# Start-up order of layer 0's input transposes, gain transpose and first weight splits across the tensor, scalar and vector engines

A Trainium2 kernel in raw Bass, reviewed for correctness before it was run.

## The reference

~~~python
import jax, jax.numpy as jnp
from jax import lax
import numpy as np
D_MODEL = 2048
BATCH = 1
SEQ = 256
DEPTH = 2
MIX_WIDTH = D_MODEL
HEAD_DIM = 128
ATTN_WIDTH = MIX_WIDTH // 2
N_HEADS = ATTN_WIDTH // HEAD_DIM
POOL_WIDTH = MIX_WIDTH - ATTN_WIDTH
POOL_WINDOWS = (2, 4, 8, 16)
N_POOL_GROUPS = len(POOL_WINDOWS)
POOL_GROUP = POOL_WIDTH // N_POOL_GROUPS
IN_WIDTH = 3 * ATTN_WIDTH + POOL_WIDTH
DILATED_CONFIGS = ((128, 1), (512, 4), (2048, 16))
Q_BLOCK = 64
ROPE_DIM = HEAD_DIM // 4
ROPE_THETA = 500000.0
D_FF = 4 * D_MODEL
EPS = 1e-6
NEG_BIG = -1e30
kernel_name = "hybrid_dilated_attn_multiscale_pool_encoder"
def rms_norm(x, g):
    xf = x.astype(jnp.float32)
    y = xf * lax.rsqrt(jnp.mean(xf * xf, axis=-1, keepdims=True) + EPS)
    return (y * g.astype(jnp.float32)).astype(x.dtype)
def partial_rope(x, positions):
    half = ROPE_DIM // 2
    inv_freq = jnp.power(ROPE_THETA, -jnp.arange(0, ROPE_DIM, 2, dtype=jnp.float32) / ROPE_DIM)
    ang = positions.astype(jnp.float32)[..., None] * inv_freq
    cos = jnp.cos(ang)[:, :, None, :]
    sin = jnp.sin(ang)[:, :, None, :]
    xr = x[..., :ROPE_DIM].astype(jnp.float32)
    x1, x2 = xr[..., :half], xr[..., half:]
    rot = jnp.concatenate([x1 * cos - x2 * sin, x2 * cos + x1 * sin], axis=-1)
    return jnp.concatenate([rot.astype(x.dtype), x[..., ROPE_DIM:]], axis=-1)
def dilated_window_attention(q, k, v, window, dilation):
    B, S, H, Dh = q.shape
    half = window // (2 * dilation)
    L = S // dilation
    nb = -(-L // Q_BLOCK)
    Lp = nb * Q_BLOCK
    kw = Q_BLOCK + 2 * half
    def to_sub(t):
        t = t.reshape(B, L, dilation, H, Dh).transpose(0, 2, 3, 1, 4)
        return jnp.pad(t, ((0, 0), (0, 0), (0, 0), (0, Lp - L), (0, 0)))
    qs, ks, vs = to_sub(q), to_sub(k), to_sub(v)
    qb = qs.reshape(B, dilation, H, nb, Q_BLOCK, Dh) * (Dh ** -0.5)
    pad = ((0, 0), (0, 0), (0, 0), (half, half), (0, 0))
    idx = jnp.arange(nb)[:, None] * Q_BLOCK + jnp.arange(kw)[None, :]
    kb = jnp.take(jnp.pad(ks, pad), idx, axis=3)
    vb = jnp.take(jnp.pad(vs, pad), idx, axis=3)
    s = jnp.einsum('brhnqd,brhnkd->brhnqk', qb, kb).astype(jnp.float32)
    key_pos = idx - half
    q_pos = jnp.arange(nb)[:, None] * Q_BLOCK + jnp.arange(Q_BLOCK)[None, :]
    rel = key_pos[:, None, :] - q_pos[:, :, None]
    valid = (jnp.abs(rel) <= half) & (key_pos[:, None, :] >= 0) & (key_pos[:, None, :] < L)
    s = jnp.where(valid, s, NEG_BIG)
    m = jnp.max(s, axis=-1, keepdims=True)
    p = jnp.exp(s - m)
    den = jnp.sum(p, axis=-1, keepdims=True)
    o = jnp.einsum('brhnqk,brhnkd->brhnqd', p.astype(vb.dtype), vb).astype(jnp.float32) / den
    lse = (m + jnp.log(den))[..., 0]
    o = o.reshape(B, dilation, H, Lp, Dh)[:, :, :, :L].transpose(0, 3, 1, 2, 4).reshape(B, S, H, Dh)
    lse = lse.reshape(B, dilation, H, Lp)[:, :, :, :L].transpose(0, 3, 1, 2).reshape(B, S, H)
    return o, lse
def dilated_mixture_attention(q, k, v):
    outs, lses = [], []
    for window, dilation in DILATED_CONFIGS:
        o, lse = dilated_window_attention(q, k, v, window, dilation)
        outs.append(o)
        lses.append(lse)
    w = jax.nn.softmax(jnp.stack(lses, axis=0), axis=0)
    out = jnp.sum(w[..., None] * jnp.stack(outs, axis=0), axis=0)
    return out.astype(q.dtype)
def multiscale_pool(u, w_pool, pool_scale):
    B, S, _ = u.shape
    uf = u.reshape(B, S, N_POOL_GROUPS, POOL_GROUP).astype(jnp.float32)
    c = jnp.pad(jnp.cumsum(uf, axis=1), ((0, 0), (1, 0), (0, 0), (0, 0)))
    pos = jnp.arange(S)
    outs = []
    for g, win in enumerate(POOL_WINDOWS):
        lo = jnp.clip(pos - win // 2, 0, S)
        hi = jnp.clip(pos + win // 2, 0, S)
        cnt = (hi - lo).astype(jnp.float32)[None, :, None]
        mean = (c[:, hi, g] - c[:, lo, g]) / cnt
        outs.append(mean - uf[:, :, g])
    pooled = jnp.stack(outs, axis=2).astype(u.dtype)
    y = jnp.einsum('bsgc,gcd->bsgd', pooled, w_pool)
    return y.reshape(B, S, POOL_WIDTH) * pool_scale
def hybrid_layer(x, positions, g_mix_pre, w_in, g_attn_out, w_pool, pool_scale, g_pool_out,
                 w_out, g_mix_post, g_ffn_pre, w_up, w_down, g_ffn_post):
    B, S, _ = x.shape
    h = rms_norm(x, g_mix_pre)
    proj = h @ w_in
    q = proj[..., :ATTN_WIDTH].reshape(B, S, N_HEADS, HEAD_DIM)
    k = proj[..., ATTN_WIDTH:2 * ATTN_WIDTH].reshape(B, S, N_HEADS, HEAD_DIM)
    v = proj[..., 2 * ATTN_WIDTH:3 * ATTN_WIDTH].reshape(B, S, N_HEADS, HEAD_DIM)
    u = proj[..., 3 * ATTN_WIDTH:]
    q = partial_rope(q, positions)
    k = partial_rope(k, positions)
    attn = dilated_mixture_attention(q, k, v).reshape(B, S, ATTN_WIDTH)
    pool = multiscale_pool(u, w_pool, pool_scale)
    mixed = jnp.concatenate([rms_norm(attn, g_attn_out), rms_norm(pool, g_pool_out)], axis=-1) @ w_out
    x = x + rms_norm(mixed, g_mix_post)
    f = jnp.square(jax.nn.relu(rms_norm(x, g_ffn_pre) @ w_up)) @ w_down
    return x + rms_norm(f, g_ffn_post)
def setup_inputs(seed: int = 0) -> dict:
    key = jax.random.key(seed)
    ks = jax.random.split(key, 16)
    f32 = jnp.float32
    def gain(k, n):
        return 1.0 + 0.05 * jax.random.normal(k, (DEPTH, n), f32)
    x = jax.random.normal(ks[0], (BATCH, SEQ, D_MODEL), f32)
    positions = jnp.broadcast_to(jnp.arange(SEQ, dtype=jnp.int32), (BATCH, SEQ))
    return {
        "x": x,
        "positions": positions,
        "g_mix_pre": gain(ks[1], D_MODEL),
        "w_in": jax.random.normal(ks[2], (DEPTH, D_MODEL, IN_WIDTH), f32) * D_MODEL ** -0.5,
        "g_attn_out": gain(ks[3], ATTN_WIDTH),
        "w_pool": jax.random.normal(ks[4], (DEPTH, N_POOL_GROUPS, POOL_GROUP, POOL_GROUP), f32) * POOL_GROUP ** -0.5,
        "pool_scale": 1.0 + 0.1 * jax.random.normal(ks[5], (DEPTH, POOL_WIDTH), f32),
        "g_pool_out": gain(ks[6], POOL_WIDTH),
        "w_out": jax.random.normal(ks[7], (DEPTH, MIX_WIDTH, D_MODEL), f32) * MIX_WIDTH ** -0.5,
        "g_mix_post": gain(ks[8], D_MODEL),
        "g_ffn_pre": gain(ks[9], D_MODEL),
        "w_up": jax.random.normal(ks[10], (DEPTH, D_MODEL, D_FF), f32) * D_MODEL ** -0.5,
        "w_down": jax.random.normal(ks[11], (DEPTH, D_FF, D_MODEL), f32) * D_FF ** -0.5,
        "g_ffn_post": gain(ks[12], D_MODEL),
    }
def reference(x, positions, g_mix_pre, w_in, g_attn_out, w_pool, pool_scale, g_pool_out,
              w_out, g_mix_post, g_ffn_pre, w_up, w_down, g_ffn_post):
    for l in range(DEPTH):
        x = hybrid_layer(x, positions, g_mix_pre[l], w_in[l], g_attn_out[l], w_pool[l],
                         pool_scale[l], g_pool_out[l], w_out[l], g_mix_post[l], g_ffn_pre[l],
                         w_up[l], w_down[l], g_ffn_post[l])
    return x
_drawn_inputs = setup_inputs
def setup_inputs(seed=0):
    import zlib
    import numpy as np
    out = dict(_drawn_inputs(seed))
    spreads = {}
    factors = {}
    for name, (base, spread) in spreads.items():
        noise = np.random.default_rng([zlib.crc32(name.encode()), seed]).standard_normal(out[name].shape)
        drawn = base * np.exp(spread * noise) if base else spread * noise
        out[name] = __import__('jax').numpy.asarray(drawn.astype(out[name].dtype))
    for name, factor in factors.items():
        out[name] = (out[name] * factor).astype(out[name].dtype)
    return out
~~~

## The kernel before

This version passed the check below.

Parts that the change does not touch are left out, as marked.

~~~python
import numpy as np
import concourse.bass as bass
from concourse import mybir
F32 = mybir.dt.float32
F32R = mybir.dt.float32r
I32 = mybir.dt.int32
ALU = mybir.AluOpType
ACT = mybir.ActivationFunctionType
AX = mybir.AxisListType
P = 128
D = 2048
SEQ = 256
DEPTH = 2
T = SEQ // P
HALF_W = D // 2
HEADS = HALF_W // 128
WINDOWS = (2, 4, 8, 16)
GROUP = HALF_W // len(WINDOWS)
D_FF = 4 * D
ROPE = 32
THETA = 500000.0
EPS = 1e-6
NEG_BIG = -1e30
CH = 512
KT = D // P
PAIRS = 4
FF_GROUPS = D_FF // D
UNITS_A = 8
CHUNKS = D // CH
HU_B1 = 2 * UNITS_A
HU_B2 = HU_B1 + CHUNKS
HU_F = HU_B2 + CHUNKS
HU_GROUP = 4 * CHUNKS
HU_LAYER = HU_F + FF_GROUPS * HU_GROUP
PAIRS_LAYER = PAIRS * HU_LAYER
ACC_B1 = UNITS_A
ACC_B2 = ACC_B1 + CHUNKS
ACC_F = ACC_B2 + CHUNKS
ACC_LAYER = ACC_F + FF_GROUPS * 2 * CHUNKS
TB_Y = 4
TB_QK = 6
TB_H2 = 14
TB_F = 18
TB_LAYER = TB_F + FF_GROUPS * CHUNKS
XG_Y = 8
XG_O = 12
XG_H2 = 16
XG_LAYER = 24
SQ_Y = 8
SQ_B2 = 10
SQ_H2 = 18
SQ_F = 26
SQ_LAYER = 34
RS_X1, RS_P, RS_A, RS_POST1, RS_X2, RS_POST2 = 0, 2, 3, 4, 6, 8
RS_LAYER = 10
COL_X1, COL_P, COL_A, COL_POST1, COL_X2, COL_POST2 = 0, 2, 4, 6, 8, 10
G_MIX, G_FFN, G_ATTN, G_POOL, G_LAYER = 0, 16, 32, 40, 48
Y_ORDER = [(0, 0), (1, 0), (0, 1), (1, 1)]
# ... lines 59 to 62 left out
BAND = P + max(WINDOWS) // 2
BAND_AT = SEQ - BAND
RING = 2 * PAIRS
RAW = PAIRS
XG_SLOTS = 2
T_INIT = 2 * CHUNKS
# ... lines 69 to 71 left out
def build(nc, x_in, positions, g_mix_pre, w_in, g_attn_out, w_pool, pool_scale, g_pool_out,
# ... lines 73 to 86 left out
    w_lo = own("w_lo", [P, RING, 2 * CH], F32R)
    r_h = region(2 * 4 * KT * SEQ)
    h_hi = at("h_hi", [P, KT, SEQ], F32R, r_h)
    h_lo = at("h_lo", [P, KT, SEQ], F32R, r_h + 4 * KT * SEQ)
    qk_t = at("qk_t", [P, 2, 2 * SEQ], F32, r_h)
    probs = at("probs", [P, 2, T, SEQ], F32, r_h + 4096)
    probs_t = at("probs_t", [P, 2, T, SEQ], F32, r_h + 8192)
    o_sq = at("o_sq", [P, 2 * SEQ], F32, r_h + 12288)
    o_sqsum = at("o_sqsum", [P, 2 * SEQ], F32, r_h + 14336)
    r_f = region(2 * 4 * KT * SEQ)
    f_hi = at("f_hi", [P, KT, SEQ], F32R, r_f)
    f_lo = at("f_lo", [P, KT, SEQ], F32R, r_f + 4 * KT * SEQ)
    w_pool_s = at("w_pool_s", [P, len(WINDOWS) * 2, GROUP], F32, r_f)
    scale_row = at("scale_row", [P, HALF_W], F32, r_f + 4 * KT * SEQ)
    r_acc = region(4 * T * D)
    acc = at("acc", [P, T, D], F32, r_acc)
# ... lines 103 to 115 left out
    rope_tmp = at("rope_tmp", [P, 4, 4, 4, ROPE // 2], F32, r_xg)
    ident = own("ident", [P, P])
    bias = own("bias", [P, T, SEQ])
    band = own("band", [P, len(WINDOWS), T, BAND])
    rows_mix = at("rows_mix", [2 * KT, P], F32, r_f)
    rows_rest = at("rows_rest", [4 * KT, P], F32, r_f + 4 * P)
    gains_d = own("gains_d", [P, 2, DEPTH + 1, KT])
    gains_half = own("gains_half", [P, 2, DEPTH + 1, KT // 2])
    gain = own("gain", [P, G_LAYER])
    cos_t = own("cos_t", [P, T, ROPE // 2])
# ... lines 126 to 142 left out
    acc_bank = [nc.alloc_psum_tensor(f"acc_bank{t}", [P, CH], F32) for t in range(T)]
    t_bank = [nc.alloc_psum_tensor(f"t_bank{n}", [P, CH], F32) for n in range(2)]
    s_bank = [nc.alloc_psum_tensor(f"s_bank{n}", [P, CH], F32) for n in range(2)]
    o_bank = nc.alloc_psum_tensor("o_bank", [P, CH], F32)
    ssa_bank = nc.alloc_psum_tensor("ssa_bank", [P, CH], F32)
    sem = nc.alloc_semaphore
    gains_loaded, pos_loaded = sem("gains_loaded"), sem("pos_loaded")
    rest_loaded, ones_made, warm_done = sem("rest_loaded"), sem("ones_made"), sem("warm_done")
    x_loaded = [sem(f"x_loaded{n}") for n in range(3)]
    raw_loaded = [sem(f"raw_loaded{p}") for p in range(RAW)]
# ... lines 153 to 164 left out
    relu_done, f_ready, fhi_made, flo_made = (sem("relu_done"), sem("f_ready"), sem("fhi_made"),
                                              sem("flo_made"))
    setup_done, gains_turned, gains_ready, gain_ready = (sem("setup_done"), sem("gains_turned"),
                                                         sem("gains_ready"), sem("gain_ready"))
    ident_made, table_step, band_ready, bias_ready = (sem("ident_made"), sem("table_step"),
# ... lines 170 to 190 left out
    with nc.Block() as block:
# ... lines 192 to 246 left out
        def _(pe):
            def pair(t, p, hu, half, hi, lo, k0, bank, first, last, result):
# ... lines 249 to 261 left out
                    mm = pe.matmul(bank[:, :], xl, wh, start=False, stop=end and k == 1)
                if t == 1:
                    mm.then_inc(w_used, 1)
                elif end:
                    mm.then_inc(acc_done, 1)
            def unit(hu, result, hi, lo, before=None):
                for n in range(4):
                    t, half = n // 2, n % 2
                    for p in range(PAIRS):
                        if before is not None:
                            before(n, p)
                        pair(t, p, hu + half, half, hi, lo, 8 * half, acc_bank[t],
                             half == 0, half == 1, result)
            def h_turns(l, h, which):
                for i in which:
                    t, c = i // CHUNKS, i % CHUNKS
                    pe.wait_ge(x_ready, l * 16 + 8 * h + i + 1)
                    if i >= 2:
                        pe.wait_ge(xg_ready, l * XG_LAYER + (0, XG_H2)[h] + i - 1)
                    for j in range(4):
                        tr = pe.transpose(t_bank[i % 2][:, h_cols(j)],
                                          x[:, t, c * CH + j * P:c * CH + (j + 1) * P],
                                          ident[:, :])
                    tr.then_inc(tb_done[i % 2], 1)
            def h_first_unit(l, h):
                def before(n, p):
                    if (n, p) == (1, 1):
                        h_turns(l, h, (4, 5))
                    if (n, p) == (2, 1):
                        h_turns(l, h, (6, 7))
                    if p % 2 == 0:
                        pe.wait_ge(st_lo, XG_SLOTS + l * XG_LAYER + (0, XG_H2)[h]
                                   + 2 * n + p // 2 + 1)
                return before
            pe.sem_inc(w_used, RING)
            for n in range(2):
                pe.sem_inc(acc_free[n], 1)
            pe.wait_ge(ident_made, 2)
            pe.wait_ge(gains_loaded, 16)
            pe.transpose(s_bank[0][:, 0:2 * KT], rows_mix[:, :], ident[0:2 * KT, 0:2 * KT]
                         ).then_inc(gains_turned, 1)
            h_turns(0, 0, (0, 1))
            pe.wait_ge(rest_loaded, 16 * 3)
            pe.transpose(s_bank[1][:, 0:4 * KT], rows_rest[:, :], ident[0:4 * KT, 0:4 * KT]
                         ).then_inc(gains_turned, 1)
            h_turns(0, 0, (2, 3))
            with pe.Fori(0, DEPTH) as l:
                hu0 = l * HU_LAYER
                a0 = l * ACC_LAYER
                xg0 = XG_SLOTS + l * XG_LAYER
                unit(hu0, a0, h_hi, h_lo, h_first_unit(l, 0))
                with pe.Fori(1, 6) as u:
                    unit(hu0 + u * 2, a0 + u, h_hi, h_lo)
                def pooled(g):
                    if g >= 2:
                        pe.wait_ge(pooled_ready, l * 4 + g - 1)
                    for ct in range(2):
                        ch = g * GROUP + ct * P
                        src = [proj[:, ch // CH, t, ch % CH:ch % CH + P] for t in range(T)]
                        dst = s_bank[g % 2]
                        o = ct * SEQ
                        pe.matmul(dst[:, o:o + BAND_AT], src[0], band[:, g, 0, 0:BAND_AT],
                                  start=True, stop=True)
                        pe.matmul(dst[:, o + BAND:o + SEQ], src[1], band[:, g, 1, BAND - BAND_AT:BAND],
                                  start=True, stop=True)
                        pe.matmul(dst[:, o + BAND_AT:o + BAND], src[0], band[:, g, 0, BAND_AT:BAND],
                                  start=True, stop=False)
                        mm = pe.matmul(dst[:, o + BAND_AT:o + BAND], src[1],
                                       band[:, g, 1, 0:BAND - BAND_AT], start=False, stop=True)
                    mm.then_inc(pooled_done, 1)
                def pool_out(g):
                    pe.wait_ge(pooled_ready, l * 4 + g + 1)
                    if g < 2:
                        pe.wait_ge(pooled_ready, l * 4 + g + 3)
                    else:
                        pe.wait_ge(y_ready, l * 4 + g - 1)
                    for t in range(T):
                        for ct in range(2):
                            mm = pe.matmul(s_bank[g % 2][:, t * GROUP:(t + 1) * GROUP],
                                           pooled_t[:, 2 * g + ct, h_cols(t)],
                                           w_pool_s[:, 2 * g + ct, :], start=ct == 0, stop=ct == 1)
                    mm.then_inc(y_done, 1)
                def y_turn(i):
                    t, c = Y_ORDER[i]
                    pe.wait_ge(y_ready, l * 4 + 2 * c + 2)
                    if i >= 2:
                        pe.wait_ge(xg_ready, l * XG_LAYER + XG_Y + i - 1)
                    for j in range(4):
                        tr = pe.transpose(t_bank[i % 2][:, h_cols(j)],
                                          y[:, c, t, h_cols(j)], ident[:, :])
                    tr.then_inc(tb_done[i % 2], 1)
                def turn_qk(c):
                    if c == 0:
                        pe.wait_ge(rope_step, l * 12 + 12)
                    for e in range(2):
# ... lines 357 to 361 left out
                        for n, first_unit in enumerate((2, 4)):
                            for t in range(T):
                                tr = pe.transpose(
                                    t_bank[e][:, n * SEQ + t * P:n * SEQ + (t + 1) * P],
                                    proj[:, first_unit + h // 4, t, h_cols(h % 4)], ident[:, :])
                        tr.then_inc(tb_done[e], 1)
                def scores(c):
                    for e in range(2):
# ... lines 370 to 374 left out
                        for t in range(T):
                            mm = pe.matmul(s_bank[e][:, t * SEQ:(t + 1) * SEQ],
                                           qk_t[:, e, h_cols(t)], qk_t[:, e, SEQ:2 * SEQ],
                                           start=True, stop=True)
                        mm.then_inc(s_done, 1)
                def turn_probs(c):
                    for e in range(2):
                        pe.wait_ge(prob_ready, l * HEADS + 2 * c + e + 1)
                        pe.wait_ge(tb_free[e], l * 8 + 2 * c + 1)
                        for kt in range(T):
                            for t in range(T):
                                tr = pe.transpose(
                                    t_bank[e][:, kt * SEQ + t * P:kt * SEQ + (t + 1) * P],
                                    probs[:, e, t, h_cols(kt)], ident[:, :])
                        tr.then_inc(tb_done[e], 1)
                def mix_values(c):
                    if c == 0:
                        for t in range(T):
                            pe.wait_ge(acc_free[t], a0 + 8 + 1)
                    else:
                        pe.wait_ge(xg_ready, l * XG_LAYER + XG_O + c)
# ... lines 396 to 404 left out
                def with_v0(n, p):
                    if (n, p) == (0, 2):
                        for t in range(T):
                            pe.wait_ge(acc_free[t], a0 + 2 + 1)
                        pe.wait_ge(band_ready, 1)
                        pooled(0)
# ... lines 411 to 421 left out
                def with_v1(n, p):
# ... lines 423 to 430 left out
                    if (n, p) == (3, 0):
                        scores(0)
                unit(hu0 + 12, a0 + 6, h_hi, h_lo, with_v0)
                unit(hu0 + 14, a0 + 7, h_hi, h_lo, with_v1)
                pe.wait_ge(st_lo, xg0 + XG_O)
                for c in range(CHUNKS):
                    for t in range(T):
                        for p in range(PAIRS):
                            pair(t, p, hu0 + HU_B1 + c, c % 2, f_hi, f_lo, 8, acc_bank[t],
                                 True, True, a0 + ACC_B1 + c)
                            if (t, p) == (0, 0):
                                turn_probs(c)
# ... lines 443 to 448 left out
                for c0 in range(0, CHUNKS, 2):
                    for t in range(T):
                        for c in (c0, c0 + 1):
                            for p in range(PAIRS):
# ... lines 453 to 456 left out
                                pair(t, p, hu0 + HU_B2 + c, c % 2, f_hi, f_lo, 0,
                                     (acc_bank, s_bank)[c % 2][t], True, True,
                                     a0 + ACC_B2 + c - min(c, 1))
                                if (c, t, p) == (0, 0, 0):
                                    pe.wait_ge(o_summed, l * 4 + 4)
# ... lines 462 to 468 left out
                                if (c, t, p) == (2, 1, 2):
                                    h_turns(l, 1, (0, 1))
                                if (c, t, p) == (3, 1, 0):
                                    h_turns(l, 1, (2, 3))
                def turn_f(g, u, t):
                    pe.wait_ge(f_ready, l * 32 + g * 8 + u * 2 + t + 1)
                    pe.wait_ge(flo_made, l * 32 + g * 8 + u * 2 + t + 1)
                    for j in range(4):
                        tr = pe.transpose(t_bank[t][:, h_cols(j)], act_f[:, t, h_cols(j)],
                                          ident[:, :])
                    tr.then_inc(tb_done[t], 1)
                def group(g, first, last):
                    hu = hu0 + HU_F + g * HU_GROUP
                    r = a0 + ACC_F + g * (2 * CHUNKS)
                    h_before = h_first_unit(l, 1) if first else None
                    def up_first(n, p):
                        if h_before is not None:
                            h_before(n, p)
                        if (n, p) == (3, 2):
                            turn_f(g, 0, 0)
                    unit(hu, r, h_hi, h_lo, up_first)
                    with pe.Fori(1, CHUNKS) as u:
                        def up_next(n, p):
                            if (n, p) == (1, 2):
                                turn_f(g, u - 1, 1)
                            if (n, p) == (3, 2):
                                turn_f(g, u, 0)
                        unit(hu + u * 2, r + u, h_hi, h_lo, up_next)
                    def down_first(n, p):
                        if (n, p) == (1, 2):
# ... lines 499 to 501 left out
                    def down_last(n, p):
                        if (n, p) in ((2, 3), (3, 1)):
                            with pe.If(l < DEPTH - 1):
                                h_turns(l + 1, 0, (0, 1) if n == 2 else (2, 3))
                    unit(hu + 2 * CHUNKS, r + CHUNKS, f_hi, f_lo, down_first)
                    with pe.Fori(1, CHUNKS - 1 if last else CHUNKS) as c:
                        unit(hu + 2 * CHUNKS + c * 2, r + CHUNKS + c, f_hi, f_lo)
                    if last:
                        unit(hu + HU_GROUP - 2, r + 2 * CHUNKS - 1, f_hi, f_lo, down_last)
                group(0, True, False)
                with pe.Fori(1, FF_GROUPS - 1) as g:
# ... lines 513 to 515 left out
        def _(act):
# ... lines 517 to 521 left out
            def stationary_hi(i, dst, slot, k):
                act.wait_ge(xg_ready, i + 1)
                act.copy(dst, xg[:, slot, :].rearrange("p (k n) -> p k n", k=k)).then_inc(st_hi, 1)
            def h_chunks(l, h, which):
                for i in which:
                    t, c = i // CHUNKS, i % CHUNKS
                    stationary_hi(l * XG_LAYER + (0, XG_H2)[h] + i,
                                  h_hi[:, 4 * c:4 * c + 4, h_cols(t)], i % 2, 4)
            def h_squares(l, h, t):
                for c in range(CHUNKS):
                    i = t * CHUNKS + c
                    act.wait_ge(x_ready, l * 16 + 8 * h + i + 1)
                    if h or i:
                        act.wait_ge(sq_done, l * SQ_LAYER + (0, SQ_H2)[h] + i)
                    act.activation(junk[:, :], x[:, t, c_cols(c)], ACT.Square,
                                   accum_out=ss_x[:, t, c:c + 1]).then_inc(sq_done, 1)
            def h_first_unit(l, h, hu):
                split_hi(hu + 1, 1, (1, 2, 3))
                h_squares(l, h, 0)
                h_chunks(l, h, range(4, 8))
                h_squares(l, h, 1)
            def take_proj(l, u, t):
                act.wait_ge(rstd_ready, T + l * RS_LAYER + RS_X1 + t + 1)
                result_stands(act, t, l * ACC_LAYER + u, l * HU_LAYER + u * 2 + 1)
                act.mul(proj_out(u, t), acc_bank[t][:, :], rstd[:, COL_X1 + t:COL_X1 + t + 1]
                        ).then_inc(acc_free[t], 1)
            def proj_out(u, t):
                if isinstance(u, int):
                    return proj[:, u, t, :]
                return proj[:, ld(u, 1), t, :].rearrange("p a c -> p (a c)")
            act.wait_ge(ones_made, 1)
            act.copy(warm[:, :], ones[:, :]).then_inc(warm_done, 1)
            x_rows = x_in[0].rearrange("(t p) d -> t p d", p=P)
            act.wait_ge(x_loaded[0], 16)
            row = 0
            for g in (g_ffn_pre, g_attn_out, g_pool_out):
                n = DEPTH * g.shape[1] // P
                act.dma_start(rows_rest[row:row + n, :], g.rearrange("l (k p) -> (l k) p", p=P)
                              ).then_inc(rest_loaded, 16)
                row += n
            act.dma_start(x[:, 0, D // 2:], x_rows[0][:, D // 2:]).then_inc(x_loaded[1], 16)
            act.dma_start(pos_i[:, :], positions[0].rearrange("(t p) -> p t", p=P),
                          allow_slow_non_contiguous=True).then_inc(pos_loaded, 16)
            split_hi(0, 0, (0,))
            act.dma_start(x[:, 1, :], x_rows[1]).then_inc(x_loaded[2], 16)
            h_chunks(0, 0, (0, 1))
            split_hi(0, 0, (1, 2))
            h_chunks(0, 0, (2, 3))
            split_hi(0, 0, (3,))
            split_hi(1, 1, (0,))
            with act.Fori(0, DEPTH) as l:
                hu0 = l * HU_LAYER
                a0 = l * ACC_LAYER
                xg0 = l * XG_LAYER
                h_first_unit(l, 0, hu0)
                take_proj(l, 0, 0)
                split_hi(hu0 + 2, 0)
                split_hi(hu0 + 3, 1)
                take_proj(l, 0, 1)
                with act.Fori(1, 6) as u:
                    take_proj(l, u, 0)
                    split_hi(hu0 + u * 2 + 2, 0)
                    split_hi(hu0 + u * 2 + 3, 1)
                    take_proj(l, u, 1)
                with act.If(l < 1):
                    act.wait_ge(angle_ready, 1)
                    act.activation(sin_t[:, :, :], rt[0][:, :, :], ACT.Sin
                                   ).then_inc(rope_table_ready, 1)
                    act.activation(cos_t[:, :, :], rt[1][:, :, :], ACT.Sin
                                   ).then_inc(rope_table_ready, 1)
                def take_pooled(g):
                    act.wait_ge(pooled_done, l * 4 + g + 1)
                    act.copy(pooled_t[:, 2 * g:2 * g + 2, :],
                             s_bank[g % 2][:, :].rearrange("p (c n) -> p c n", c=2)
                             ).then_inc(pooled_ready, 1)
                for g in range(4):
                    take_pooled(g)
                take_proj(l, 6, 0)
                split_hi(hu0 + 14, 0)
                split_hi(hu0 + 15, 1)
                take_proj(l, 6, 1)
                act.wait_ge(y_ready, l * 4 + 4)
                for t in range(T):
                    act.wait_ge(sq_done, l * SQ_LAYER + SQ_Y + t)
                    act.activation(junk_y[:, :, :], y[:, :, t, :], ACT.Square,
                                   accum_out=ss_p[:, t:t + 1]).then_inc(sq_done, 1)
                for i in range(4):
                    t, c = Y_ORDER[i]
# ... lines 610 to 636 left out
                def take_mix(t, c):
                    act.wait_ge(rstd_ready, T + l * RS_LAYER + RS_P + 1)
                    result_stands(act, t, a0 + ACC_B1 + c, hu0 + HU_B1 + c)
                    act.mul(acc[:, t, c_cols(c)], acc_bank[t][:, :],
                            rstd[:, COL_P + t:COL_P + t + 1]).then_inc(acc_free[t], 1)
# ... lines 642 to 665 left out
                def mix_square(t, c):
                    post_square(SQ_B2, mix_order(t, c), a0 + ACC_B2 + c, t, c)
                mix_square(0, 0)
                mix_square(0, 1)
# ... lines 670 to 676 left out
                split_hi(hu_f, 0)
                h_chunks(l, 1, (0, 1))
                mix_square(1, 2)
                h_chunks(l, 1, (2, 3))
                split_hi(hu_f + 1, 1, (0,))
                mix_square(1, 3)
                def activate(g, u, t):
                    act.wait_ge(rstd_ready, T + l * RS_LAYER + RS_X2 + t + 1)
                    result_stands(act, t, a0 + ACC_F + g * 8 + u,
                                  hu0 + HU_F + g * HU_GROUP + u * 2 + 1)
                    act.activation(act_f[:, t, :], acc_bank[t][:, :], ACT.Relu,
                                   scale=rstd[:, COL_X2 + t:COL_X2 + t + 1]
                                   ).then_inc(acc_free[t], 1)
                    act.wait_ge(acc_free[t], 1 + a0 + ACC_F + g * 8 + u + 1)
                    act.activation(act_f[:, t, :], act_f[:, t, :], ACT.Square
                                   ).then_inc(f_ready, 1)
# ... lines 693 to 704 left out
                def group(g, first, last):
                    hu = hu0 + HU_F + g * HU_GROUP
                    if first:
                        h_first_unit(l, 1, hu)
                    with act.Fori(0, CHUNKS) as u:
                        up_unit(g, u, hu + u * 2)
                    if not last:
# ... lines 712 to 714 left out
                        return
                    r = a0 + ACC_F + g * 8 + CHUNKS
                    with act.Fori(0, CHUNKS - 1) as c:
                        post_square(SQ_F, c * 2, r + c, 0, c)
# ... lines 719 to 722 left out
                    post_square(SQ_F, 2 * c, r + c, 0, c)
                    with act.If(l < DEPTH - 1):
                        split_hi(hu + HU_GROUP, 0)
                        h_chunks(l + 1, 0, (0, 1))
                        h_chunks(l + 1, 0, (2, 3))
                        split_hi(hu + HU_GROUP + 1, 1, (0,))
                    post_square(SQ_F, 2 * c + 1, r + c, 1, c)
# ... lines 730 to 735 left out
        def _(dve):
# ... lines 737 to 752 left out
                                  accum_out=mean_sq[:, col:col + 1]).then_inc(mean_ready, 1)
            def add_posts(l, h, which):
                for i in which:
                    t, c = i // CHUNKS, i % CHUNKS
                    col = (COL_POST2, COL_POST1)[h] + t
                    dve.wait_ge(rstd_ready, l * RS_LAYER + h * (RS_POST1 + T) + t + 1)
                    dve.wait_ge(post_ready, l * 4 * CHUNKS + h * (2 * CHUNKS)
                                + (ff_order, mix_order)[h](t, c) + 1)
                    dve.scalar_tensor_tensor(x[:, t, c_cols(c)], acc[:, t, c_cols(c)],
                                             rstd[:, col:col + 1], x[:, t, c_cols(c)],
                                             ALU.mult, ALU.add).then_inc(x_ready, 1)
            def h_chunks(l, h, which):
                for i in which:
                    dve.wait_ge(tb_done[i % 2], l * TB_LAYER + (0, TB_H2)[h] + i // 2 + 1)
                    scaled(l * XG_LAYER + (0, XG_H2)[h] + i, i % 2, t_bank[i % 2],
                           (G_MIX, G_FFN)[h] + 4 * (i % CHUNKS), 4)
            def mean_x(l, h, t):
                dve.wait_ge(sq_done, l * SQ_LAYER + (0, SQ_H2)[h] + 4 + 4 * t)
                mean((COL_X1, COL_X2)[h] + t, ss_x[:, t, :])
            def h_first_unit(l, h, hu):
                add_posts(l, h, (4, 5))
                split_lo(hu + 1, 1, (2, 3))
                mean_x(l, h, 0)
                h_chunks(l, h, (4, 5))
                add_posts(l, h, (6, 7))
                h_chunks(l, h, (6, 7))
            dve.sem_inc(lo_made, RAW)
            dve.sem_inc(flo_made, T)
            dve.memset(ones[:, :], 1.0).then_inc(ones_made, 1)
            dve.memset(rstd[:, :], 1.0).then_inc(setup_done, 1)
            dve.memset(acc[:, 1, :], 0.0).then_inc(setup_done, 1)
            dve.memset(gains_d[:, :, DEPTH, :], 0.0).then_inc(setup_done, 1)
            dve.memset(gains_half[:, :, DEPTH, :], 0.0).then_inc(setup_done, 1)
            dve.wait_ge(gains_turned, 1)
            dve.tensor_copy(gain[:, G_MIX:G_MIX + KT], s_bank[0][:, 0:KT]).then_inc(gain_ready, 1)
            dve.tensor_copy(gains_d[:, 0, 0:DEPTH, :],
                            s_bank[0][:, 0:2 * KT].rearrange("p (l k) -> p l k", l=DEPTH)
                            ).then_inc(gains_ready, 1)
            dve.wait_ge(x_loaded[0], 16)
            dve.sem_inc(x_ready, 2)
            dve.wait_ge(gain_ready, 1)
            h_chunks(0, 0, (0, 1))
            split_lo(0, 0, (0,))
            dve.wait_ge(x_loaded[1], 16)
            dve.sem_inc(x_ready, 2)
            split_lo(0, 0, (1,))
            h_chunks(0, 0, (2, 3))
            split_lo(0, 0, (2, 3))
            dve.wait_ge(gains_turned, 2)
            half = KT // 2
            for at_col, n, src in ((G_FFN, KT, 0), (G_ATTN, half, 2 * KT), (G_POOL, half, 3 * KT)):
                dve.tensor_copy(gain[:, at_col:at_col + n], s_bank[1][:, src:src + n]
                                ).then_inc(gain_ready, 1)
            dve.tensor_copy(gains_d[:, 1, 0:DEPTH, :],
                            s_bank[1][:, 0:2 * KT].rearrange("p (l k) -> p l k", l=DEPTH)
                            ).then_inc(gains_ready, 1)
            for n in range(2):
                src = s_bank[1][:, (2 + n) * KT:(3 + n) * KT]
                dve.tensor_copy(gains_half[:, n, 0:DEPTH, :],
                                src.rearrange("p (l k) -> p l k", l=DEPTH)).then_inc(gains_ready, 1)
            split_lo(1, 1, (0, 1))
            dve.wait_ge(gain_ready, 4)
            dve.wait_ge(gains_ready, 4)
            dve.wait_ge(setup_done, 4)
            dve.wait_ge(x_loaded[2], 16)
            with dve.Fori(0, DEPTH) as l:
                hu0 = l * HU_LAYER
                a0 = l * ACC_LAYER
                xg0 = l * XG_LAYER
                h_first_unit(l, 0, hu0)
                split_lo(hu0 + 2, 0)
                mean_x(l, 0, 1)
                split_lo(hu0 + 3, 1)
                with dve.Fori(1, 6) as u:
                    split_lo(hu0 + u * 2 + 2, 0)
                    split_lo(hu0 + u * 2 + 3, 1)
                dve.wait_ge(rope_table_ready, 2)
                dve.wait_ge(st_lo, xg0 + XG_Y + XG_SLOTS)
                hr = ROPE // 2
                for t in range(T):
                    dve.wait_ge(acc_free[t], 1 + a0 + 6)
                    qk = proj[:, 2:6, t, :].rearrange("p u (h d) -> p u h d", d=P)
                    x1, x2 = qk[:, :, :, 0:hr], qk[:, :, :, hr:ROPE]
                    cs = cos_t[:, t, None, None, :].to_broadcast([P, 4, 4, hr])
                    sn = sin_t[:, t, None, None, :].to_broadcast([P, 4, 4, hr])
                    step = l * 12 + t * 6
                    if t:
                        dve.wait_ge(rope_step, step)
# ... lines 841 to 848 left out
                def scale_pooled(g):
                    dve.wait_ge(y_done, l * 4 + g + 1)
                    row = scale_row[:, g * GROUP:(g + 1) * GROUP]
                    dve.tensor_tensor(y[:, g // 2, :, (g % 2) * GROUP:(g % 2 + 1) * GROUP],
                                      s_bank[g % 2][:, :].rearrange("p (t n) -> p t n", t=T),
                                      row[:, None, :].to_broadcast([P, T, GROUP]), ALU.mult
                                      ).then_inc(y_ready, 1)
# ... lines 856 to 872 left out
                def masked_scores(c):
                    for e in range(2):
# ... lines 875 to 878 left out
                        dve.scalar_tensor_tensor(
                            probs[:, e].rearrange("p t n -> p (t n)"), s_bank[e][:, :],
                            float(P) ** -0.5, bias[:, :, :].rearrange("p t n -> p (t n)"),
                            ALU.mult, ALU.add).then_inc(score_ready, 1)
# ... lines 883 to 917 left out
                def mixed(t, c):
                    result_stands(dve, t, a0 + ACC_B2 + c, hu0 + HU_B2 + c)
                    dve.scalar_tensor_tensor(acc[:, t, c_cols(c)],
                                             (acc_bank, s_bank)[c % 2][t][:, :],
                                             rstd[:, COL_A + t:COL_A + t + 1],
                                             acc[:, t, c_cols(c)], ALU.mult, ALU.add
# ... lines 924 to 941 left out
                add_posts(l, 1, range(4))
                h_chunks(l, 1, (0, 1))
                split_lo(hu_f, 0, (0, 1, 2))
                mixed(1, 2)
                h_chunks(l, 1, (2, 3))
                split_lo(hu_f, 0, (3,))
                mixed(1, 3)
# ... lines 949 to 957 left out
                def down_sum(g, c, t, first):
                    result_stands(dve, t, a0 + ACC_F + g * 8 + CHUNKS + c,
                                  hu0 + HU_F + g * HU_GROUP + 2 * CHUNKS + c * 2 + 1)
                    dst = acc[:, t, ld(c * CH, CH)]
# ... lines 962 to 966 left out
                def group(g, first, last):
# ... lines 968 to 975 left out
                    if first:
                        h_first_unit(l, 1, hu)
                        up_unit(0, True)
                    with dve.Fori(1 if first else 0, CHUNKS) as u:
# ... lines 980 to 995 left out
                    add_posts(l + 1, 0, range(4))
                    with dve.If(l < DEPTH - 1):
                        dve.wait_ge(gain_ready, 4 + 2 * l + 2)
                        h_chunks(l + 1, 0, (0, 1))
                        split_lo(hu + HU_GROUP, 0, (0, 1, 2))
                        h_chunks(l + 1, 0, (2, 3))
                        split_lo(hu + HU_GROUP, 0, (3,))
                    down_sum(g, c, 1, first)
                    with dve.If(l < DEPTH - 1):
                        split_lo(hu + HU_GROUP + 1, 1, (0,))
                    mean_post(SQ_F, ff_order(1, c), COL_POST2, 1)
                    with dve.If(l < DEPTH - 1):
                        split_lo(hu + HU_GROUP + 1, 1, (1,))
                group(0, True, False)
# ... lines 1010 to 1014 left out
        def _(pool):
            def stationary_lo(i, hi, lo, slot, k):
                pool.wait_ge(st_hi, i + 1)
                pool.tensor_tensor(lo, xg[:, slot, :].rearrange("p (k n) -> p k n", k=k),
                                   hi.bitcast(F32), ALU.subtract).then_inc(st_lo, 1)
            def h_chunks(l, h, which):
                for i in which:
                    t, c = i // CHUNKS, i % CHUNKS
                    stationary_lo(l * XG_LAYER + (0, XG_H2)[h] + i,
                                  h_hi[:, 4 * c:4 * c + 4, h_cols(t)],
                                  h_lo[:, 4 * c:4 * c + 4, h_cols(t)], i % 2, 4)
            def h_first_unit(l, h):
                root(l, (RS_X1, RS_X2)[h], (COL_X1, COL_X2)[h])
                h_chunks(l, h, range(4, 8))
                root(l, (RS_X1, RS_X2)[h] + 1, (COL_X1, COL_X2)[h] + 1)
            def root(l, rs, col, n=1):
# ... lines 1031 to 1041 left out
            pool.sem_inc(post_ready, T_INIT)
            pool.memset(ident[:, :], 0.0).then_inc(ident_made, 1)
            pool.memset(minus_half[:, :], -0.5).then_inc(table_step, 1)
            pool.wait_ge(ident_made, 1)
            pool.affine_select(ident[:, :], ident[:, :], [[-1, P]], ALU.not_equal, 1.0, base=0,
                               channel_multiplier=1).then_inc(ident_made, 1)
            pool.wait_ge(table_step, 1)
# ... lines 1049 to 1183 left out
_INS = ("x", "positions", "g_mix_pre", "w_in", "g_attn_out", "w_pool", "pool_scale", "g_pool_out",
        "w_out", "g_mix_post", "g_ffn_pre", "w_up", "w_down", "g_ffn_post")
def kernel(**inputs):
# ... lines 1187 to 1190 left out
    for name in _INS:
        a = np.ascontiguousarray(inputs[name])
        arrays[f"in_{name}"] = a
        args.append(nc.dram_tensor(f"in_{name}", a.shape, mybir.dt.from_np(a.dtype),
                                   kind="ExternalInput").ap())
    out = nc.dram_tensor("out", (1, SEQ, D), F32, kind="ExternalOutput").ap()
# ... lines 1197 to 1200 left out
~~~

## The change

The change lets the first matmuls of layer 0 start sooner. The tensor engine turns only input chunks 0 and 1 ahead of the layer loop. Chunks 2 and 3 and the transpose of the remaining gain rows move into the first unit, under `pe.If(l < 1)`, so they overlap matmuls that need only the first two chunks. The scalar and vector streams are reordered to match: high parts of the first chunks are copied earlier, and two weight low splits run before the wait for the second half of x.

~~~diff
--- before.py
+++ after.py
@@ -300,17 +300,21 @@
             pe.wait_ge(gains_loaded, 16)
             pe.transpose(s_bank[0][:, 0:2 * KT], rows_mix[:, :], ident[0:2 * KT, 0:2 * KT]
                          ).then_inc(gains_turned, 1)
             h_turns(0, 0, (0, 1))
-            pe.wait_ge(rest_loaded, 16 * 3)
-            pe.transpose(s_bank[1][:, 0:4 * KT], rows_rest[:, :], ident[0:4 * KT, 0:4 * KT]
-                         ).then_inc(gains_turned, 1)
-            h_turns(0, 0, (2, 3))
             with pe.Fori(0, DEPTH) as l:
                 hu0 = l * HU_LAYER
                 a0 = l * ACC_LAYER
                 xg0 = XG_SLOTS + l * XG_LAYER
-                unit(hu0, a0, h_hi, h_lo, h_first_unit(l, 0))
+                def with_u0(n, p):
+                    if (n, p) == (0, 3):
+                        with pe.If(l < 1):
+                            h_turns(l, 0, (2, 3))
+                            pe.wait_ge(rest_loaded, 16 * 3)
+                            pe.transpose(s_bank[1][:, 0:4 * KT], rows_rest[:, :],
+                                         ident[0:4 * KT, 0:4 * KT]).then_inc(gains_turned, 1)
+                    h_first_unit(l, 0)(n, p)
+                unit(hu0, a0, h_hi, h_lo, with_u0)
                 with pe.Fori(1, 6) as u:
                     unit(hu0 + u * 2, a0 + u, h_hi, h_lo)
                 def pooled(g):
                     if g >= 2:
@@ -561,11 +565,12 @@
                 row += n
             act.dma_start(x[:, 0, D // 2:], x_rows[0][:, D // 2:]).then_inc(x_loaded[1], 16)
             act.dma_start(pos_i[:, :], positions[0].rearrange("(t p) -> p t", p=P),
                           allow_slow_non_contiguous=True).then_inc(pos_loaded, 16)
+            h_chunks(0, 0, (0,))
             split_hi(0, 0, (0,))
+            h_chunks(0, 0, (1,))
             act.dma_start(x[:, 1, :], x_rows[1]).then_inc(x_loaded[2], 16)
-            h_chunks(0, 0, (0, 1))
             split_hi(0, 0, (1, 2))
             h_chunks(0, 0, (2, 3))
             split_hi(0, 0, (3,))
             split_hi(1, 1, (0,))
@@ -791,12 +796,11 @@
             dve.wait_ge(x_loaded[0], 16)
             dve.sem_inc(x_ready, 2)
             dve.wait_ge(gain_ready, 1)
             h_chunks(0, 0, (0, 1))
-            split_lo(0, 0, (0,))
+            split_lo(0, 0, (0, 1))
             dve.wait_ge(x_loaded[1], 16)
             dve.sem_inc(x_ready, 2)
-            split_lo(0, 0, (1,))
             h_chunks(0, 0, (2, 3))
             split_lo(0, 0, (2, 3))
             dve.wait_ge(gains_turned, 2)
             half = KT // 2
~~~

## The check

The check is the build for the chip, then a run in the instruction-level simulator with its race detector on. The run must end, and the outputs must be finite and agree with the reference within bounds. The ways it can end:

A. it passes
B. a data race: two accesses to the same memory (SBUF, PSUM or DRAM) that nothing orders, a PSUM bank conflict among them
C. a semaphore race: a wait that different increments can meet, or an increment or clear that is not ordered with a wait and can change what the wait sees
D. deadlock or hang: instructions wait on each other for ever, whether the build finds the cycle, the simulator stops, or the run times out
E. NaN or inf turns up in an output or on the way
F. wrong values: finite, but they differ from the reference by more than the check allows
G. a read of memory that was never written or still holds another tile's data, or an access out of bounds
H. the build refuses the kernel: no space, an operand or instruction that the hardware rules do not allow, or a check of the builder such as low-precision accumulation
I. the chip stops the program with an error

## The review, before the run

**Cross-engine order at start-up (highest risk).** The tensor engine executes in program order. `unit` calls `before(n, p)` and then `pair(...)`. With the hook at `(n, p) == (0, 3)`, the tensor stream in layer 0 is:

- turns 0 and 1
- pairs (0,0), (0,1), (0,2)
- turns 2 and 3
- the gain transpose
- pair (0,3)

Each pair multiplies the high and low stationary parts by its own weight slot. The body of `pair` is partly hidden. However, `w_lo` has `RING = 2 * PAIRS` slots, one per pair and half, and the version before was race-free, so a pair must wait for its own low split. Pair (0,2) therefore needs half-unit 0's low split of p=2.

The new vector stream is:

- `h_chunks(0, 0, (0, 1))`
- `split_lo(0, 0, (0, 1))`
- the wait on `x_loaded[1]`, then `dve.sem_inc(x_ready, 2)`
- `h_chunks(0, 0, (2, 3))`
- `split_lo(0, 0, (2, 3))`

So the low split of p=2 comes after chunk 2. Chunk 2 waits on `tb_done[i % 2]` with value `i // 2 + 1`, that is `tb_done[0] >= 2`. Turn 0 supplies the first increment. The only possible second one is turn 2, which now sits behind pair (0,2).

The cycle is: tensor pair (0,2) waits for low split 2; the vector engine issues that split only after chunk 2; chunk 2 waits for turn 2; turn 2 follows pair (0,2). No other visible stream makes low splits or increments `tb_done[0]` this early.

In the old order, turns 2 and 3 preceded every pair, so placing splits 2 and 3 after chunks 2 and 3 was harmless. The scalar stream would support the hook: `split_hi(0, 0, (1, 2))` precedes its `h_chunks(0, 0, (2, 3))`, so three high parts exist. The vector stream provides only two low parts. A hook at (0,2), or `split_lo(0, 0, (0, 1, 2))` ahead of the chunks, would break the cycle.

**Other engines once this stops.** The scalar engine reaches chunk 2 and waits for `xg_ready >= 3`, which the vector engine never gives. The GpSimd low part of chunk 2 waits on `st_hi`. Nothing outside the cycle can release it.

**Pairs (0,0) and (0,1).** They wait for `st_lo` at 3, and the p=2 hook waits for 4, with `XG_SLOTS = 2`. Those are chunks 0 and 1, which are available. Low splits 0 and 1 need high splits 0 and 1. The scalar engine issues those after its chunks 0 and 1, which need only `xg_ready` 1 and 2. These can run.

**Moved scalar work.** `x[:, 1, :]` is now loaded after chunk 1's copy. Chunks 0 to 3 read only t=0, so nothing early depends on it. Safe.

**`x_ready`.** Turns 2 and 3 need 3 and 4, supplied by the second `dve.sem_inc(x_ready, 2)`. That increment precedes the blocked vector chunk. Safe.

**Gain transpose.** `gains_turned` still reaches 2 in total. Its vector wait follows `split_lo(0, 0, (2, 3))`, so it lies beyond the stall. `s_bank[1]` has no other user that early, because `pooled(1)` comes in unit 6. Safe.

**Later layers.** `pe.If(l < 1)` skips the extra turns when l=1. `down_last` has already issued turns 0 to 3 for the next layer, so `tb_done` counts agree. The `If` form with a loop variable is already used in this stream.

**Shapes and numerics.** Operands, slices and the accumulation order into `acc_bank` are unchanged. The transposes between matmuls write `t_bank` and `s_bank`, which are separate tensors from the open `acc_bank` group.

The least trustworthy place is the hook at (0,3) against `split_lo(0, 0, (2, 3))`. The only doubt is the hidden wait inside `pair`, and a coarser wait would block even earlier.

Chances: A 4%, B 1%, C 1%, D 91%, E 0.5%, F 0.5%, G 1%, H 1%, I 0%.

Forecast: D

## The result

The version deadlocked.

~~~text
DeadlockException: Deadlock detected!
simulate(): machine quiescent with 21 timeline(s) still parked — deadlock:
  core 0 I-1023: parked on DeviceAcquire { device: Engine { engine: PE, component: WAIT_STAGE }, role: OTHER, parts: DeviceParts { mask: 65535, mode: 0 } }
  core 0 I-1023: parked on SemWait { wait: SyncWait { sync_type: semaphore, id: 117, ant_name: Some("lo_made"), wait_mode: sem_ge_reg, wait_value: None, wait_reg: Some("PE_tmp_1020") }, receive_overhead_ns: 29 }
  core 0 I-1024: parked on DeviceAcquire { device: Engine { engine: PE, component: WAIT_STAGE }, role: OTHER, parts: DeviceParts { mask: 65535, mode: 0 } }
  core 0 I-1025: parked on DeviceAcquire { device: Engine { engine: PE, component: WAIT_STAGE }, role: OTHER, parts: DeviceParts { mask: 65535, mode: 0 } }
  core 0 I-1026: parked on DeviceAcquire { device: Engine { engine: PE, component: WAIT_STAGE }, role: OTHER, parts: DeviceParts { mask: 65535, mode: 0 } }
  core 0 I-1027: parked on DeviceAcquire { device: Engine { engine: PE, component: WAIT_STAGE }, role: OTHER, parts: DeviceParts { mask: 65535, mode: 0 } }
  core 0 I-1028: parked on DeviceAcquire { device: Engine { engine: PE, component: WAIT_STAGE }, role: OTHER, parts: DeviceParts { mask: 65535, mode: 0 } }
  core 0 I-1030: parked on DeviceAcquire { device: Engine { engine: PE, component: WAIT_STAGE }, role: OTHER, parts: DeviceParts { mask: 65535, mode: 0 } }
  core 0 I-4592: parked on SemWait { wait: SyncWait { sync_type: semaphore, id: 127, ant_name: Some("xg_ready"), wait_mode: sem_ge_imm, wait_value: Some(3), wait_reg: None }, receive_overhead_ns: 8 }
  core 0 I-4594: parked on DeviceAcquire { device: Engine { engine: Activation, component: WAIT_STAGE }, role: OTHER, parts: DeviceParts { mask: 65535, mode: 0 } }
  core 0 I-4596: parked on DeviceAcquire { device: Engine { engine: Activation, component: WAIT_STAGE }, role: OTHER, parts: DeviceParts { mask: 65535, mode: 0 } }
  core 0 I-6309: parked on SemWait { wait: SyncWait { sync_type: semaphore, id: 122, ant_name: Some("tb_done0"), wait_mode: sem_ge_imm, wait_value: Some(2), wait_reg: None }, receive_overhead_ns: 11 }
  core 0 I-7849: parked on SemWait { wait: SyncWait { sync_type: semaphore, id: 128, ant_name: Some("st_hi"), wait_mode: sem_ge_imm, wait_value: Some(3), wait_reg: None }, receive_overhead_ns: 35 }
  core 0 I-7851: parked on DeviceAcquire { device: Engine { engine: Pool, component: WAIT_STAGE }, role: OTHER, parts: DeviceParts { mask: 65535, mode: 0 } }
[cut]
~~~

## The repair

A later version passed the same check. Against the failing version:

~~~diff
--- before.py
+++ after.py
@@ -300,19 +300,19 @@
             pe.wait_ge(gains_loaded, 16)
             pe.transpose(s_bank[0][:, 0:2 * KT], rows_mix[:, :], ident[0:2 * KT, 0:2 * KT]
                          ).then_inc(gains_turned, 1)
             h_turns(0, 0, (0, 1))
             with pe.Fori(0, DEPTH) as l:
                 hu0 = l * HU_LAYER
                 a0 = l * ACC_LAYER
                 xg0 = XG_SLOTS + l * XG_LAYER
                 def with_u0(n, p):
-                    if (n, p) == (0, 3):
+                    if (n, p) == (0, 2):
                         with pe.If(l < 1):
                             h_turns(l, 0, (2, 3))
                             pe.wait_ge(rest_loaded, 16 * 3)
                             pe.transpose(s_bank[1][:, 0:4 * KT], rows_rest[:, :],
                                          ident[0:4 * KT, 0:4 * KT]).then_inc(gains_turned, 1)
                     h_first_unit(l, 0)(n, p)
                 unit(hu0, a0, h_hi, h_lo, with_u0)
                 with pe.Fori(1, 6) as u:
                     unit(hu0 + u * 2, a0 + u, h_hi, h_lo)
~~~

## Why

**The fault.** In layer 0 the tensor engine issues turns 2 and 3 too late for the order in which the vector engine works.

The tensor stream, in code order:

- `h_turns(0, 0, (0, 1))`
- the pairs of `unit` with n=0, p=0, 1, 2
- the hook at `if (n, p) == (0, 3):`, with `h_turns(l, 0, (2, 3))` and the gain transpose
- pair (0,3)

The hook runs before the pair of its own p, so pair (0,2) comes before turn 2.

The vector stream, in code order:

- `h_chunks(0, 0, (0, 1))`
- `split_lo(0, 0, (0, 1))`
- the wait on `x_loaded[1]` and `dve.sem_inc(x_ready, 2)`
- `h_chunks(0, 0, (2, 3))`
- `split_lo(0, 0, (2, 3))`

So chunk 2 comes before the low split of p=2.

Chunk 2 waits for `tb_done[i % 2]` at `i // 2 + 1`. With l=0 and i=2 that is `tb_done[0] >= 2`. Turn 0 gave the first increment and turn 2 gives the second. Turn 2 stands behind pair (0,2), which waits for a low split that stands behind chunk 2. Each engine waits for something that the other holds later in its own program.

**How the message reads.** The tensor engine is parked on `lo_made`, with further tensor instructions queued behind it on the PE wait stage. The line with `tb_done0` and value 2 matches chunk 2's wait on the vector engine.

Two more waits are consequences. `xg_ready` at 3 is `act.wait_ge(xg_ready, i + 1)` for i=2. `st_hi` at 3 is `pool.wait_ge(st_hi, i + 1)` for i=2. Both depend on chunk 2, and neither holds anything that the tensor or vector wait needs.

The `lo_made` value is in a register and is not printed, and the body of `pair` is left out. That the stuck pair is (0,2) follows by elimination. A vector engine standing at chunk 2 has already passed splits 0 and 1, so pairs (0,0) and (0,1) have their low parts. Turn 2 precedes pair (0,3).

**The repair.** One line changes: the hook moves from `(0, 3)` to `(0, 2)`. Turns 2 and 3 now come after pairs (0,0) and (0,1), which of the low splits need only 0 and 1, and before pair (0,2).

The needs of the moved turns are met ahead of chunk 2. `x_ready` at 3 and 4 comes from the second `dve.sem_inc(x_ready, 2)`. `xg_ready` at 1 and 2 comes from chunks 0 and 1. Chunk 2 then gets its second `tb_done[0]`, splits 2 and 3 follow, and pair (0,2) can start. The cycle is gone, so this is a cure, and the repaired version passed.

**Lines with no part in it.** The repair leaves the reordered scalar lines as they are in the failing version. So does the merged `split_lo(0, 0, (0, 1))`: split 1 preceded chunk 2 before the change as well. The gain transpose stays inside the hook; the vector wait on `gains_turned` at 2 comes after `split_lo(0, 0, (2, 3))`. The `pe.If(l < 1)` is also unchanged.

**Not settled.** The list is cut, so not every parked instruction is shown. Moving low split 2 ahead of the chunks might also have worked; this was not run.

## On a chip

A chip would very probably hang too: this is a true cycle of semaphore waits between two in-order programs, and the Trainium skill's "Debugging Trainium Hangs" names an unsatisfiable set of waits as a cause of hangs. The tensor engine's reordering does not help, since "TensorE: Matmul & The Clock Gate" says that only weight loads are pulled ahead and matmuls, of which a transpose is one, stay in program order. No run on a chip is shown.

## The review in hindsight

The review named the cause and the letter. The deciding step was to write out both streams with the new hook in place and find the source of the second increment: "The only possible second one is turn 2, which now sits behind pair (0,2)." It did not need the hidden body of `pair`. It inferred the wait on the low split from the slot ring and the clean run before, and the tool's `lo_made` line bears this out. It also foretold the stalled `xg_ready` wait at 3 and named the hook at (0,2) as a way out, which is the repair that passed.

One detail is imprecise. It says of high splits 0 and 1 that the scalar engine "issues those after its chunks 0 and 1". High split 0 in fact stands between the copies of chunk 0 and chunk 1. This does not touch the verdict, because both chunks and both splits can run. Its other suggested cure, `split_lo(0, 0, (0, 1, 2))` ahead of the chunks, was not run.

## What to carry to other kernels

When a producer step is moved later, into a loop that consumes what another engine makes, write out in order the programs of the engines involved. For each wait, check that its supplying increment does not stand behind a wait that depends on it. A hook that runs before iteration p comes after all the work of iteration p-1, so count how many iterations the other engine can feed before it needs the moved step. Here two low splits were ready and the hook let three pairs go first; moving it by one pair was enough.
